# A change to a kernel

A Trainium2 kernel in raw Bass. Each change is traced through the code before it is run; then its result is given, and at the end why.

## The inputs

From the reference program:

~~~python
D_MODEL = 1024
BATCH = 1
SEQ = 256
DEPTH = 4
N_MIXERS = 3
N_MEM = 256
GRID_W = 64
HEAD_DIM = 64
ROPE_THETA = 10000.0
LN_EPS = 1e-5
RMS_EPS = 1e-6
MASK_VALUE = -1e30
FNET_GROUPS = 4
GQA_Q_HEADS = D_MODEL // HEAD_DIM
GQA_KV_HEADS = GQA_Q_HEADS // 4
Q_BLOCK = 128
DIL_PAIRS = ((128, 1), (512, 4), (2048, 16))
DIL_GROUPS = len(DIL_PAIRS)
DIL_HEADS = D_MODEL // HEAD_DIM
DIL_WIDTH = DIL_GROUPS * DIL_HEADS * HEAD_DIM
MEM_HEADS = 4
MEM_WIDTH = MEM_HEADS * HEAD_DIM
BRANCH_WIDTH = D_MODEL
INNER = BRANCH_WIDTH + MEM_WIDTH
TAIL = INNER + MEM_WIDTH
COLS_A = TAIL
COLS_B = GQA_Q_HEADS * HEAD_DIM + 2 * GQA_KV_HEADS * HEAD_DIM + TAIL
COLS_C = 3 * DIL_WIDTH + TAIL
N_LAYERS_A = (DEPTH + 2) // 3
N_LAYERS_B = (DEPTH + 1) // 3
N_LAYERS_C = DEPTH // 3
DEEPNORM_ALPHA = (2.0 * DEPTH) ** 0.25
DEEPNORM_BETA = (8.0 * DEPTH) ** -0.25
DEPTH_2 = 2
CHUNK = 128
D_MIX = D_MODEL
GMLP_HEADS = 4
GMLP_HEAD_DIM = 64
GMLP_W = GMLP_HEADS * GMLP_HEAD_DIM
SSD_HEADS = 6
def setup_inputs(seed=0):
    out = dict(first_inputs(seed))
    for name, value in second_inputs(seed + 1).items():
        if name != "x":
            out[name + "_2"] = value
    return out
def setup_inputs(seed=0):
    import zlib
    import numpy as np
    out = dict(_drawn_inputs(seed))
    spreads = {}
    factors = {'mem': 2.999,
     'w_mem_kv': 2.778,
     'q_norm_g': 8.0,
     'k_norm_g': 8.0,
     'gmlp_v_norm_g_2': 21.351,
     'gmlp_b_s_2': 8.0,
     'ssd_conv_b_2': 2.865,
     'ssd_norm_g_2': 4.023,
     'mla_q_norm_g_2': 8.0,
     'mla_kv_norm_g_2': 8.0,
     'final_norm_g_2': 22.465,
     'norm_mlp_g_2': 2.864}
    for name, (base, spread) in spreads.items():
        noise = np.random.default_rng([zlib.crc32(name.encode()), seed]).standard_normal(out[name].shape)
        drawn = base * np.exp(spread * noise) if base else spread * noise
        out[name] = __import__('jax').numpy.asarray(drawn.astype(out[name].dtype))
    for name, factor in factors.items():
        out[name] = (out[name] * factor).astype(out[name].dtype)
    return out
~~~

## The kernel

This version passes the check below. Parts that the changes do not touch are left out, as marked.

~~~python
from contextlib import ExitStack
import numpy as np
import concourse.bass as bass
from concourse import mybir
F32 = mybir.dt.float32
F32R = mybir.dt.float32r
I32 = mybir.dt.int32
ACT = mybir.ActivationFunctionType
ALU = mybir.AluOpType
AX = mybir.AxisListType
P = 128
S = 256
NB = S // P
D = 1024
KT = D // P
DH = 64
# ... lines 17 to 31 left out
UV = 512
SSD_H = 6
SSD_W = SSD_H * DH
# ... lines 35 to 39 left out
M_H = 6
D_FF = 4096
C_UV, C_Z, C_XBC = 0, UV, UV + SSD_W
# ... lines 43 to 48 left out
SPLIT_SLOTS = 3
# ... lines 50 to 54 left out
def constants():
# ... lines 56 to 66 left out
    upto = (i[:, None] <= i[None, :]).astype(np.float64)
# ... lines 68 to 78 left out
    rc, rs = rope(t // 64, DH // 2)
# ... lines 80 to 101 left out
def build(nc, A, out):
    _, n_kept = constants()
    with ExitStack() as ctx:
# ... lines 105 to 128 left out
        split_t = sb("split_t", [P, 2, 512])
        stat = sb("stat", [P, 512])
        ARENA = 9676
        arena = sb("arena", [P, ARENA])
        bank = [ctx.enter_context(nc.psum_tensor(f"bank{i}", [P, 512], F32)) for i in range(8)]
        def K(name):
            at, n = CONST_AT[name]
            return const[:, at:at + n]
# ... lines 137 to 142 left out
            def at(self, key):
                return self.order.setdefault(key, len(self.order) + 1)
            def after(self, key):
                return self.sem, self.at(key)
            def next(self, key):
                self.made += 1
                assert self.at(key) == self.made, (key, self.at(key), self.made)
                self.unit[key] = len(units) - 1
                return 1
        every = []
        product_done = Steps("product_done")
        act_read = Steps("act_read")
        dve_read = Steps("dve_read")
# ... lines 156 to 191 left out
        xbc_ready = Steps("xbc_ready")
        conv_done = Steps("conv_done")
# ... lines 194 to 204 left out
        vector_step = Steps("vector_step")
# ... lines 206 to 216 left out
        unit_done = {}
        open_unit = {}
# ... lines 219 to 253 left out
        zg = view(3200, NB, SSD_W)
        xbcT = view(4096, 5, S + 3)
        mqT = view(4096, M_H, S)
        xs = view(5632, NB, SSD_W)
        kvtok = view(6400, NB, 768)
        ktok = view(7936, NB, 576)
# ... lines 260 to 265 left out
        decay = const[:, tables_at:tables_at + NB * SSD_H * P].rearrange("p (i t) -> p i t", t=P)
        ws_raw = K("dilated_mask")[:, 0:512].rearrange("p (h s) -> p h s", h=4)
        wsT = K("dilated_mask")[:, 512:1024].rearrange("p (h t) -> p h t", h=4)
        b_tok = view(3968, P)
        x_dec = view(9292, SSD_W)
        assert CONST_AT["mla_cos"][0] >= tables_at + NB * SSD_H * P
        uv = gate[:, 0:4, :].rearrange("p a b -> p (a b)").rearrange("p (b n) -> p b n", b=NB)
        mkvT = gate[:, 4:10, :]
        conv = prob[:, :, :].rearrange("p a b -> p (a b)")[:, 0:1280].rearrange("p (t s) -> p t s", t=5)
        gf = gate[:, 0:4, :].rearrange("p a b -> p (a b)")
        def S_(at, n):
            return stat[:, at:at + n]
# ... lines 278 to 287 left out
        for nm, n in (("mix", 8), ("mlp", 8), ("conv_w", 20), ("conv_b", 5), ("cq", 3), ("ckv", 2), ("ssd", 3), ("bs", 4)):
            col_at[nm] = (n_b, n)
            n_b += 2 * n
        assert n_b == N_COL_B
        def col(nm, l):
            at, n = col_at[nm]
# ... lines 294 to 302 stand in the diff
        LAYERS = [("a", 0), ("b", 0), ("c", 0), ("a", 1)]
        LAYER_NAMES = [f"{k}{j}" for k, j in LAYERS] + [("d0", "mix")]
        BY_SCALAR = [(0, 0), (0, 1), (1, 1)]
        C_SECTIONS = [("qk", 0), ("v", 0), ("qk", 1), ("gates",), ("qk", 2), ("v", 1), ("qk", 3)]
        C_EARLY_GATES = (4, 0, 1, "qm")
# ... lines 308 to 316 left out
        C_BANK = {}
# ... lines 318 to 338 left out
        B_CHUNK_BANK = ((2, 3), (0, 2), (0, 1))
# ... lines 340 to 346 left out
        def _(pe):
            def unit(source):
                u = len(units)
                units.append(source)
                pe.wait_ge(w_split.sem, w_split.at(u))
                slot, (_, kts, n) = u % SPLIT_SLOTS, source
                return u, [w[:, slot, 0:kts * n].rearrange("p (k n) -> p k n", k=kts) for w in (w_hi, w_lo)]
            def mm3(o, lhs, rhs, start, stop):
                nc.tensor.matmul(o, lhs[0], rhs[0], start=start, stop=False)
                nc.tensor.matmul(o, lhs[0], rhs[1], start=False, stop=False)
                return nc.tensor.matmul(o, lhs[1], rhs[0], start=False, stop=stop)
            def hT(k, b=None):
                cols = slice(0, S) if b is None else slice(b * P, (b + 1) * P)
                return h_hi[:, k, cols], h_lo[:, k, cols]
# ... lines 361 to 393 left out
            def token_major(keys, banks, sources, act, reader=act_read, hidden=None, opened=True, closed=True):
                for b in range(NB):
                    if opened and banks[b] in left:
                        pe.wait_ge(*left[banks[b]])
                    left[banks[b]] = reader.after(keys[b])
                o = [bank[banks[b]] for b in range(NB)]
                k0 = 0
                for s, source in enumerate(sources):
                    u, w = unit(source)
                    _, kts, n = source
                    step = kts if hidden is None else 2
                    for k2, b in [(k2, b) for k2 in range(0, kts, step) for b in range(NB)]:
                        last_unit = s == len(sources) - 1
                        for k in range(k2, k2 + step):
                            if hidden is not None and b == 0 and k % 2 == 0:
                                pe.wait_ge(h_ready.sem, h_ready.at((hidden, (k0 + k) // 2)))
                            i = mm3(o[b][:, 0:n], act(k0 + k, b), [a[:, k, :] for a in w],
                                    opened and s == 0 and k == 0, closed and last_unit and k == kts - 1)
                        if k2 + step < kts:
                            continue
                        if last_unit and closed:
                            i.then_inc(product_done.sem, product_done.next(keys[b]))
                        elif b == NB - 1:
                            i.then_inc(product_done.sem, product_done.next(("unit", u)))
                    unit_done[u] = keys[NB - 1] if last_unit and closed else ("unit", u)
                    k0 += kts
# ... lines 420 to 444 left out
            def stream_tiles(L, added, n):
                for j in (2 * n, 2 * n + 1):
# ... lines 447 to 449 left out
                    for b in range(NB):
                        pe.wait_ge(dve_read.sem, dve_read.at((*added, n, b)))
# ... lines 452 to 478 left out
                        m.then_inc(product_done.sem, product_done.next(("unit", u)))
# ... lines 480 to 503 left out
            for li, (kind, j) in enumerate(LAYERS):
# ... lines 505 to 607 left out
                elif kind == "b":
                    w = A["w_in_b"][0]
                    def half_chunk(c, kh):
                        banks = B_CHUNK_BANK[c]
# ... lines 612 to 626 left out
                                    m.then_inc(product_done.sem, product_done.next(("unit", u)))
# ... lines 628 to 734 left out
                else:
                    w = A["w_in_c"][0]
                    def half_chunk(c, i):
                        g, kh = i // 2, i % 2
                        banks = [C_BANK["qk", c, g, b] for b in range(NB)]
# ... lines 740 to 755 left out
                                    m.then_inc(product_done.sem, product_done.next(("unit", u)))
                        unit_done[u] = (L, "p", c, g, 1) if kh == 1 else ("unit", u)
                    def half_values(vh, i):
                        g, kh = i // 2, i % 2
                        banks = [C_BANK["v", vh, g, b] for b in range(NB)]
                        u, (hi, lo) = unit(rows_of(w, kh * 512, 4, 2 * DIL_W + g * D + vh * 512, 512))
                        for b in range(NB):
# ... lines 763 to 770 left out
                            elif b == 1:
                                m.then_inc(product_done.sem, product_done.next(("unit", u)))
# ... lines 773 to 780 left out
                    def pair_scores(q):
# ... lines 782 to 794 left out
                        for n in range(2 if kind == "m" else 3):
                            for par in range(2):
# ... lines 797 to 800 left out
                                else:
                                    c0, c1, ks = ((0, S, slice(0, S)), (S, S + P, qs), (S + P, 512, qs))[n]
# ... lines 803 to 911 left out
            for j in range(4):
                pe.wait_ge(tiles_read.sem, tiles_read.at((L, "zt", j)))
                n = j // 2
                for b in range(NB):
# ... lines 916 to 925 left out
                    elif b == NB - 1:
                        i.then_inc(product_done.sem, product_done.next(("xt", j)))
            for l in range(2):
                L = f"d{l}"
                w = A["w_in_2"][l]
                if l == 1:
                    for n in range(2):
# ... lines 933 to 941 stand in the diff
                    left[b] = reader.after(key)
                    return bank[b]
                def channels(u, n):
                    feature_major((L, "xbc", u), XBC_BANK[u], rows_of(w, 0, KT, C_XBC + u * 256, n), hT, reader=xbc_scaled)
                def row_broadcast():
# ... lines 947 to 952 left out
                def turn_latents(t):
                    for b in range(NB):
                        pe.wait_ge(latent_normal.sem, latent_normal.at((L, "cq" if t < 2 else "ck", b)))
                    a, ks = (cqt[:, :, SSD_H:], ((0, 1), (2,))[t]) if t < 2 else (ckt, (0, 1))
                    transposes((L, "lt", t), LATENT_BANK[t], [a[:, b, k * P:(k + 1) * P] for k in ks for b in range(NB)], r_ready)
                def cumulated():
                    pe.wait_ge(steps_ready.sem, steps_ready.at((L, "dtA")))
                    o = taken(CUM_BANK, dve_read, (L, "cum"))
# ... lines 961 to 974 stand in the diff
                        for b in range(NB):
                            o = taken(QB_BANK[2 * n + b], act_read, (L, "qb", n, b))
                            for k in range(3):
                                if n + b == 0 and k % 2 == 0:
                                    pe.wait_ge(r_ready.sem, r_ready.at((L, "lt", k // 2)))
                                i = mm3(o[:, 0:288], rT(5 + k, b), [a[:, k, n * 288:(n + 1) * 288] for a in wq], k == 0, k == 2)
                            i.then_inc(product_done.sem, product_done.next((L, "qb", n, b)))
                    unit_done[u] = (L, "qb", 1, 1)
                def keys_values():
                    u, wkv = unit(rows_of(A["mla_w_kvb_2"][l], 0, 2, 0, 768))
                    pe.wait_ge(r_ready.sem, r_ready.at((L, "lt", 2)))
                    for n in range(2):
                        for b in range(NB):
                            o = taken(KV_BANK[2 * n + b], act_read, (L, "kv", n, b))
                            for k in range(2):
                                i = mm3(o[:, 0:384], rT(8 + k, b), [a[:, k, n * 384:(n + 1) * 384] for a in wkv], k == 0, k == 1)
                            i.then_inc(product_done.sem, product_done.next((L, "kv", n, b)))
                    unit_done[u] = (L, "kv", 1, 1)
                def turn_channels():
                    pe.wait_ge(xbc_ready.sem, xbc_ready.at(L))
# ... lines 995 to 1006 left out
                def spatial_weights():
                    pe.wait_ge(ws_loaded, 16 * (l + 1))
                    transposes((L, "wst"), WST_BANK, [ws_raw[:, h, :] for h in range(4)], dve_read)
# ... lines 1010 to 1041 left out
                def spatial():
                    pe.wait_ge(gmlp_ready.sem, gmlp_ready.at((L, "v")))
                    pe.wait_ge(dve_read.sem, dve_read.at((L, "wst")))
# ... lines 1045 to 1086 left out
                def mix_out(n, kh, bs=range(NB)):
# ... lines 1088 to 1096 left out
                    for k, b in steps:
# ... lines 1098 to 1105 left out
                        elif k == 3 and b == NB - 1:
                            i.then_inc(product_done.sem, product_done.next(("unit", u)))
# ... lines 1108 to 1112 left out
                proj("ck", CK_BANK, C_CKV, KVR)
                channels(0, 256)
                row_broadcast()
                turn_latents(0)
                turn_latents(1)
                channels(1, 256)
                turn_latents(2)
# ... lines 1120 to 1130 stand in the diff
                for h in range(M_H):
                    dve_read.at((L, "s", h))
                proj_half("uv", UV_BANK, C_UV, UV, 0)
                state()
                within_chunks()
# ... lines 1136 to 1238 left out
        def _(act):
            def round_unit(u):
                _, kts, n = units[u]
                act.wait_ge(w_loaded[u % RAW_SLOTS], 16 * sum(len(units[n][0].shape) - 2 for n in range(u % RAW_SLOTS, u + 1, RAW_SLOTS)))
                if u >= SPLIT_SLOTS:
                    act.wait_ge(product_done.sem, product_done.at(unit_done[u - SPLIT_SLOTS]))
                nc.scalar.activation(w_hi[:, u % SPLIT_SLOTS, 0:kts * n], w_raw[:, u % RAW_SLOTS, 0:kts * n], ACT.Copy).then_inc(w_rounded.sem, w_rounded.next(u))
            def round_weights(key, ahead=SPLIT_SLOTS):
                for u in range(w_rounded.made, min(N_UNITS, product_done.unit[key] + 1 + ahead)):
                    round_unit(u)
            def evac(key, dst, src, func=ACT.Copy, scale=1.0, bias=0.0, ahead=SPLIT_SLOTS):
                round_weights(key, ahead)
                act.wait_ge(product_done.sem, product_done.at(key))
                args = {} if func == ACT.Copy else {"bias": bias}
                nc.scalar.activation(dst, src, func, scale=scale, **args).then_inc(act_read.sem, act_read.next(key))
# ... lines 1254 to 1261 left out
            for j in range(4):
                act.wait_ge(product_done.sem, product_done.at(("mem", "t", j)))
                nc.scalar.activation(flat2(r_hi[:, 2 * j:2 * j + 2, :]), bank[4 + j][:, :], ACT.Copy).then_inc(split_hi.sem, split_hi.next(("mem", j)))
# ... lines 1265 to 1275 left out
            nc.scalar.activation(ident_r[:], ident, ACT.Copy).then_inc(tables_rounded.sem, tables_rounded.next(0))
            evac(("mem", "k"), flat2(mkT[:, :, :]), bank[4][:, :])
            evac(("mem", "v"), flat2(mv[:, :, :]), bank[5][:, :])
            for li, (kind, j) in enumerate(LAYERS):
# ... lines 1280 to 1282 left out
                if kind == "a":
                    def spectrum():
                        for g in range(4):
# ... lines 1286 to 1289 left out
                            nc.scalar.activation(spectra[:, 0, g, 1, :, :], o[:, :, P:0:-1], ACT.Copy).then_inc(spectrum_read.sem, spectrum_read.next((L, "f1", g, 0)))
# ... lines 1291 to 1392 left out
                else:
# ... lines 1394 to 1452 left out
                    def v_section(vh, turned, before):
                        for i in range(6):
                            heads("v", vh, i, turned=(turned, 2) if i == before else None)
                            if i % 2:
                                if (vh, i) == (1, 1):
                                    act.wait_ge(product_done.sem, product_done.at((L, "ao", 1)))
                                for b in range(NB):
# ... lines 1460 to 1462 left out
                                    nc.scalar.activation(cv[:, b, i // 2, :], bank[C_BANK["v", vh, i // 2, b]][:, :], ACT.Copy).then_inc(values_read.sem, values_read.next(key))
# ... lines 1464 to 1467 left out
                    for n, u in enumerate(C_EARLY_GATES):
                        heads("gates", n, turned=(1, 2) if n == 1 else None)
                        if u == "qm":
                            round_weights((L, "qm"), 1)
                            act.wait_ge(product_done.sem, product_done.at((L, "qm")))
                            nc.scalar.activation(flat2(c_qmT), bank[C_BANK["gates", n, 0]][:, :], ACT.Copy, scale=0.125).then_inc(gate_read.sem, gate_read.next((L, "qm")))
# ... lines 1474 to 1477 left out
                    nc.scalar.activation(flat2(gate[:, 8:10, :]), flat2(gate[:, 8:10, :]), ACT.Silu).then_inc(gate_ready.sem, gate_ready.next((L, "early")))
# ... lines 1479 to 1483 left out
                    nc.scalar.activation(flat2(gate[:, 4:6, :]), bank[2][:, :], ACT.Silu).then_inc(gate_read.sem, gate_read.next((L, "gate", 2)))
# ... lines 1485 to 1494 left out
                    nc.scalar.activation(flat2(gate[:, 6:8, :]), flat2(gate[:, 6:8, :]), ACT.Silu).then_inc(gate_ready.sem, gate_ready.next((L, "late")))
# ... lines 1496 to 1505 left out
            def row_squares(squares, a, total, key):
                if square_sum.made:
                    act.wait_ge(square_sum.sem, square_sum.made)
                nc.scalar.activation(squares, a, ACT.Square, accum_out=total).then_inc(square_sum.sem, square_sum.next(key))
# ... lines 1510 to 1512 left out
            for l in range(2):
# ... lines 1514 to 1523 left out
                else:
# ... lines 1525 to 1527 left out
                    for n in range(2):
                        for b in range(NB):
                            act.wait_ge(dve_read.sem, dve_read.at(("d0", "dn", n, b)))
                            half_squares(L, "mix", b, n)
                def half_chunk_read(nm, b, dst, src, func, scale=1.0):
                    evac((L, nm, b), dst, src, func, scale=scale, ahead=2 + b)
# ... lines 1534 to 1536 left out
                def pair_exp(p):
                    for h in (2 * p, 2 * p + 1):
# ... lines 1539 to 1541 left out
                        for b, (c0, c1) in enumerate(((0, P), (P, P + S))):
                            if b == 0:
                                act.wait_ge(row_max.sem, row_max.at((L, h)))
                            else:
                                act.wait_ge(dve_read.sem, dve_read.at((L, "s", h)))
# ... lines 1547 to 1560 left out
                def latent_squares(nm, a, c0, n, s0):
                    for b in range(NB):
                        act.wait_ge(act_read.sem, act_read.at((L, nm, b)))
# ... lines 1564 to 1570 left out
                for b in range(NB):
                    half_chunk_read("ck", b, ckt[:, b, :], bank[CK_BANK[b]][:, 0:KVR], ACT.Identity, S_(8 + b, 1))
                latent_squares("ck", ckt, 0, KV_RANK, 2)
                evac((L, "rms"), masked[:, 0, 0:S], bank[RMS_BANK][:, 0:S])
                latents_hi(0)
                latents_hi(1)
                round_weights((L, "xbc", 1))
                latents_hi(2)
# ... lines 1579 to 1613 stand in the diff
                for m in range(2):
                    ins = nc.scalar.activation(r_hi[:, 2 + m, :], bank[MIXER_BANK[0]][:, m * S:(m + 1) * S], ACT.Identity, scale=col("ssd", l)[:, m:m + 1])
                ins.then_inc(split_hi.sem, split_hi.next((L, "bt", 0)))
                act.wait_ge(product_done.sem, product_done.at((L, "bt", 1)))
                nc.scalar.activation(r_hi[:, 4, :], bank[MIXER_BANK[1]][:, 0:S], ACT.Identity, scale=col("ssd", l)[:, 2:3]).then_inc(split_hi.sem, split_hi.next((L, "bt", 1)))
                pair_exp(0)
                act.wait_ge(product_done.sem, product_done.at((L, "at")))
                nc.scalar.activation(flat2(r_hi[:, 0:2, :]), bank[GATING_BANK][:, :], ACT.Copy).then_inc(split_hi.sem, split_hi.next((L, "at")))
# ... lines 1622 to 1627 left out
                nc.scalar.activation(flat2(r_hi[:, 5:7, :]), bank[HEAD_BANK[0]][:, :], ACT.Copy).then_inc(split_hi.sem, split_hi.next((L, "co", 0)))
                pair_turned(2)
                act.wait_ge(product_done.sem, product_done.at((L, "co", 1)))
                nc.scalar.activation(r_hi[:, 7, :], bank[HEAD_BANK[1]][:, 0:S], ACT.Copy).then_inc(split_hi.sem, split_hi.next((L, "co", 1)))
# ... lines 1632 to 1635 left out
                for n in range(2):
                    for b in range(NB):
                        act.wait_ge(dve_read.sem, dve_read.at((L, "wo", n, b)))
# ... lines 1639 to 1654 left out
            for n in range(2):
                for b in range(NB):
                    act.wait_ge(dve_read.sem, dve_read.at(("d1", "dn", n, b)))
                    half_squares("end", "end", b, n)
        @block.vector
        def _(dve):
            v = nc.vector
            def weights(key, ahead=SPLIT_SLOTS - 1):
                for u in range(w_split.made, min(N_UNITS, product_done.unit[key] + 1 + ahead)):
                    _, kts, n = units[u]
                    s, m = u % SPLIT_SLOTS, kts * n
                    dve.wait_ge(w_rounded.sem, w_rounded.at(u))
                    v.tensor_tensor(w_lo[:, s, 0:m], w_raw[:, u % RAW_SLOTS, 0:m], w_hi[:, s, 0:m].bitcast(F32), ALU.subtract)\
                        .then_inc(w_split.sem, w_split.next(u))
            def product(key, ahead=SPLIT_SLOTS - 1):
                weights(key, ahead)
                dve.wait_ge(product_done.sem, product_done.at(key))
# ... lines 1672 to 1680 left out
            MUL, ADD, SUB = ALU.mult, ALU.add, ALU.subtract
# ... lines 1682 to 1741 left out
            def normal_half(L, src):
                v.tensor_scalar(z[:, 1, 0:512], src, S_(154, 1), S_(9, 1), SUB, MUL).then_inc(rows_normal_v.sem, rows_normal_v.next(L))
            def gated(L, j, key, src, parts=range(3), ahead=SPLIT_SLOTS - 1):
                t, pair = split_t[:, 0, :], slice(2 * j, 2 * j + 2)
                for part in parts:
# ... lines 1747 to 1752 left out
                    else:
                        dve.wait_ge(gated_hi.sem, gated_hi.at((L, j)))
                        v.tensor_tensor(flat2(r_lo[:, pair, :]), t, flat2(r_hi[:, pair, :]).bitcast(F32), SUB).then_inc(r_ready.sem, r_ready.next((L, j)))
# ... lines 1756 to 1777 left out
            v.tensor_tensor(flat2(dft_lo[:, :, :]), const_once, flat2(dft_hi[:, :, :]).bitcast(F32), SUB).then_inc(tables_split.sem, tables_split.next("lo"))
            for li, (kind, j) in enumerate(LAYERS):
# ... lines 1780 to 1898 left out
                else:
# ... lines 1900 to 1928 left out
                    def pair_max(q):
                        kind, _, b = C_PAIRS[q]
                        for par in range(2):
# ... lines 1932 to 1936 left out
                            else:
                                if q >= 2:
                                    product((L, "t", q - 2, par), 0)
                                v.tensor_tensor_reduce(out=c_slot(q, par), in0=bank[4 + par][:, :], in1=mask[:, b, :], scale=-1.0,
                                                       scalar=BIG, op0=ADD, op1=ALU.min, accum_out=S_(16 + 4 * sl, 1)).then_inc(dve_read.sem, dve_read.next((L, "s", q, par)))
# ... lines 1942 to 2000 left out
            def add_rows(key, n, b, o, factor=None):
# ... lines 2002 to 2004 left out
                ins.then_inc(dve_read.sem, dve_read.next(key))
# ... lines 2006 to 2012 left out
            for l in range(2):
# ... lines 2014 to 2016 left out
                def latent(i, nm, a, c0, n):
                    for b in range(NB):
                        dve.wait_ge(square_sum.sem, square_sum.at((L, nm, b)))
                    ts(S_(104 + 2 * i, 2), S_(44 + 2 * i, 2), 1.0 / n, 1e-6, MUL, ADD)
                    rsqrt(S_(108 + 2 * i, 2), S_(104 + 2 * i, 2), S_(112 + 2 * i, 2))
                    for b in range(NB):
                        v.tensor_scalar(a[:, b, c0:c0 + n], a[:, b, c0:c0 + n], S_(108 + 2 * i + b, 1), None, MUL).then_inc(latent_normal.sem, latent_normal.next((L, nm, b)))
# ... lines 2024 to 2031 left out
                def softplus():
# ... lines 2033 to 2041 left out
                    stt(q, q, 1.0, w1, ADD, MUL)
                    ts(val, val, 0.0, None, ALU.max)
                    stt(dt, q, 2.0, val, MUL, ADD)
                    v.tensor_tensor(S_(64, 12).rearrange("p (b h) -> p b h", b=NB), dt.rearrange("p (b h) -> p b h", b=NB), a_neg[:, l, :].unsqueeze(1).to_broadcast([P, NB, SSD_H]), MUL).then_inc(steps_ready.sem, steps_ready.next((L, "dtA")))
                    dve.wait_ge(steps_ready.sem, steps_ready.made)
                kr, kt_, ku = S_(320, 64), S_(384, 64), ckt[:, :, KV_RANK:KVR]
                cos_m = K("mla_cos").rearrange("p (b d) -> p b d", b=NB)
# ... lines 2049 to 2054 stand in the diff
                    tt(kr, kr, kt_, ADD)
                def scale_channels(u, n):
                    product((L, "xbc", u), 1)
                    dve.wait_ge(act_read.sem, act_read.at((L, "rms")))
                    v.tensor_tensor(xbcT[:, 2 * u:2 * u + n, 3:3 + S], bank[XBC_BANK[u]][:, 0:n * S].rearrange("p (t s) -> p t s", t=n),
                                    masked[:, 0, 0:S].unsqueeze(1).to_broadcast([P, n, S]), MUL).then_inc(xbc_scaled.sem, xbc_scaled.next((L, "xbc", u)))
                cw, cb = col("conv_w", l), col("conv_b", l)
                def convolve(u, tiles):
                    dve.wait_ge(xbc_scaled.sem, xbc_scaled.at((L, "xbc", u)))
                    done = {}
                    for k in (3, 0, 1, 2):
                        for t in tiles:
                            if k == 3:
                                ins = v.tensor_scalar(conv[:, t, :], xbcT[:, t, 3:3 + S], cw[:, 15 + t:16 + t], cb[:, t:t + 1], MUL, ADD)
                            else:
                                dve.wait_ge(vector_step.sem, done[t])
                                ins = v.scalar_tensor_tensor(conv[:, t, :], xbcT[:, t, k:k + S], cw[:, 5 * k + t:5 * k + t + 1], conv[:, t, :], MUL, ADD)
                            if (t, k) == (4, 2):
                                ins.then_inc(conv_done.sem, conv_done.next(L))
                            else:
                                ins.then_inc(vector_step.sem, vector_step.next(vector_step.made))
                                done[t] = vector_step.made
                    dve.wait_ge(vector_step.sem, vector_step.made)
                gains = [col("cq", l)[:, k:k + 1] for k in range(3)] + [col("ckv", l)[:, k:k + 1] for k in range(2)]
                def latents_lo(t):
                    dve.wait_ge(split_hi.sem, split_hi.at((L, "lt", t)))
                    for m in range(1 if t == 1 else 2):
                        k = (0, 2, 3)[t] + m
                        ins = v.scalar_tensor_tensor(r_lo[:, 5 + k, :], bank[LATENT_BANK[t]][:, m * S:(m + 1) * S], gains[k],
                                                     r_hi[:, 5 + k, :].bitcast(F32), MUL, SUB)
                    ins.then_inc(r_ready.sem, r_ready.next((L, "lt", t)))
                cum = S_(464, 24)
                def cumulated():
                    product((L, "cum"))
                    v.tensor_copy(cum, bank[CUM_BANK][:, 0:24]).then_inc(dve_read.sem, dve_read.next((L, "cum")))
                    dve.wait_ge(dve_read.sem, dve_read.made)
# ... lines 2091 to 2104 stand in the diff
                            dve.wait_ge(act_read.sem, act_read.at((L, "qb", n, b)))
                    rot = split_t[:, 0, 0:384].rearrange("p (b h d) -> p b h d", b=NB, h=M_H)
                    qr = [qtok[:, b, :].rearrange("p (h d) -> p h d", h=M_H)[:, :, DH:M_QK] for b in range(NB)]
                    for b in range(NB):
                        for r in range(2):
                            ins = v.tensor_tensor(rot[:, b, :, 16 * r:16 * r + 16], qr[b][:, :, 16 - 16 * r:32 - 16 * r],
                                                  sin_m[:, b, 16 * r:16 * r + 16].unsqueeze(1).to_broadcast([P, M_H, 16]), MUL)
# ... lines 2112 to 2115 left out
                    for b in range(NB):
                        ins = v.tensor_tensor(qr[b], qr[b], rot[:, b, :, :], ADD)
                    ins.then_inc(roped.sem, roped.next((L, "q")))
                def build_keys():
                    for n in range(2):
                        for b in range(NB):
# ... lines 2122 to 2128 stand in the diff
                    dve.wait_ge(exp_small.sem, exp_small.at((L, "end")))
                    tt(S_(490, 6), S_(136, 6), dt[:, 0:6], MUL)
                    dve.wait_ge(act_read.sem, act_read.at((L, "xs", 0)))
                    v.tensor_tensor(x_dec.rearrange("p (h d) -> p h d", h=SSD_H), xs[:, 0, :].rearrange("p (h d) -> p h d", h=SSD_H), S_(490, 6).unsqueeze(2).to_broadcast([P, SSD_H, DH]), MUL).then_inc(state_in.sem, state_in.next(L))
                def skip_rows():
                    for c in range(NB):
                        dve.wait_ge(act_read.sem, act_read.at((L, "xs", c)))
                        ins = v.tensor_tensor(y_b[:, c, :].rearrange("p (h d) -> p h d", h=SSD_H), xs[:, c, :].rearrange("p (h d) -> p h d", h=SSD_H),
                                              d_skip[:, l, :].unsqueeze(2).to_broadcast([P, SSD_H, DH]), MUL)
                    link(ins)
                def chunk_weights():
                    product((L, "cb", 1), 1)
                    for c in range(NB):
                        for g in range(2):
                            dve.wait_ge(exp_seg.sem, exp_seg.at((L, c, g)))
                            for h in range(3):
                                i = c * SSD_H + 3 * g + h
                                ins = v.scalar_tensor_tensor(decay[:, i, :], decay[:, i, :], dt[:, i:i + 1],
                                                             bank[CB_BANK][:, g * S + c * P:g * S + (c + 1) * P], MUL, MUL)
                            ins.then_inc(decay_ready.sem, decay_ready.next((L, c, g)))
                def spatial_weights():
                    product((L, "wst"), 1)
                    v.tensor_tensor(wsT, bank[WST_BANK][:, :].rearrange("p (h t) -> p h t", h=4), K("upto").unsqueeze(1).to_broadcast([P, 4, P]), MUL).then_inc(dve_read.sem, dve_read.next((L, "wst")))
                yf = flat2(y_b)
                def state_rows():
                    t3 = split_t[:, 0, 0:SSD_W]
                    for c in range(NB):
                        product((L, "yd", c), 1)
                        v.tensor_tensor(y_b[:, c, :], y_b[:, c, :], bank[YD_BANK[c]][:, 0:SSD_W], ADD).then_inc(state_read.sem, state_read.next((L, "yd", c)))
                    product((L, "yo", 1), 1)
                    for g in range(2):
                        v.tensor_tensor(t3[:, 192 * g:192 * g + 192].rearrange("p (h d) -> p h d", h=3),
                                        bank[YO_BANK][:, 192 * g:192 * g + 192].rearrange("p (h d) -> p h d", h=3),
                                        S_(142 + 3 * g, 3).unsqueeze(2).to_broadcast([P, 3, DH]), MUL).then_inc(state_read.sem, state_read.next((L, "yo", g)))
                    dve.wait_ge(state_read.sem, state_read.made)
                    tt(y_b[:, 1, :], y_b[:, 1, :], t3, ADD)
                    for b in range(NB):
                        dve.wait_ge(act_read.sem, act_read.at((L, "z", b)))
                    v.tensor_tensor(yf, yf, flat2(zg), MUL).then_inc(z_gated.sem, z_gated.next(L))
                def spatial_norm():
                    for b in range(NB):
                        dve.wait_ge(square_sum.sem, square_sum.at((L, "uv", b)))
# ... lines 2171 to 2181 left out
                        ins = v.scalar_tensor_tensor(uu, og[:, k, :, :], col("bs", l)[:, k:k + 1], uu, ADD, MUL)
                    ins.then_inc(gating_read.sem, gating_read.next((L, "gm")))
                def mixer_norm():
# ... lines 2185 to 2188 left out
                    v.tensor_tensor(y4, y4, S_(500, 4).unsqueeze(2).to_broadcast([P, 4, 192]), MUL).then_inc(mixer_out.sem, mixer_out.next((L, "b")))
                def split_lo(key, dst, src, hi, flow, gain=None):
                    dve.wait_ge(split_hi.sem, split_hi.at(key))
                    if gain is None:
                        v.tensor_tensor(dst, src, hi.bitcast(F32), SUB).then_inc(flow.sem, flow.next(key))
# ... lines 2194 to 2198 left out
                def pair_max(p):
                    for h in (2 * p, 2 * p + 1):
                        product((L, "s", h), 0)
                        o = bank[4 + h % 2]
                        for b, (c0, c1) in enumerate(((0, P), (P, P + S))):
# ... lines 2204 to 2209 left out
                            if b == 1:
                                ins.then_inc(dve_read.sem, dve_read.next((L, "s", h)))
# ... lines 2212 to 2228 left out
                    ts(row[:, 652:664], row[:, 652:664], -1.0, None, MUL)
                link(v.memset(xbcT[:, :, 0:3], 0.0))
                step_inputs()
                weights((L, "ck", 1), 1)
                latent(0, "cq", cqt, SSD_H, Q_RANK)
# ... lines 2234 to 2265 stand in the diff
                pair_max(0)
                gains = [col("ssd", l)[:, k:k + 1] for k in range(3)]
                split_lo((L, "bt", 0), flat2(r_lo[:, 2:4, :]), bank[MIXER_BANK[0]][:, :], flat2(r_hi[:, 2:4, :]), r_ready, gains[0:2])
                split_lo((L, "bt", 1), r_lo[:, 4, :], bank[MIXER_BANK[1]][:, 0:S], r_hi[:, 4, :], r_ready, gains[2:3])
                spatial_gate()
# ... lines 2271 to 2288 left out
                for e in range(8):
                    for u in range(2):
# ... lines 2291 to 2295 left out
                        v.tensor_tensor(flat2(r_lo[:, t0:t0 + 2, :]), f, flat2(r_hi[:, t0:t0 + 2, :]).bitcast(F32), SUB).then_inc(r_ready.sem, r_ready.next((L, "up", e, u)))
# ... lines 2297 to 2323 left out
~~~

## The check

Each version is built for the chip and then run in the instruction-level simulator with its race detector on. The run must end, and the outputs must be finite and agree with the reference within bounds. A version can fail by a data race, a semaphore race, a deadlock, NaN or inf, wrong values, a read of memory that it has not written, or a refusal by the build. The simulator fills memory that was never written with NaN and refuses most reads of bytes that still belong to an earlier tile.

## Change 1, to the kernel above

~~~diff
--- before.py
+++ after.py
@@ -294,9 +294,9 @@
             return col_b[:, at + l * n:at + (l + 1) * n]
         ROW_A_DMAS, ROW_B_DMAS = 4, 8 + 6
         CQ_BANK, CK_BANK, XBC_BANK, RMS_BANK, LATENT_BANK = (4, 5), (6, 7), (0, 1, 2), 3, (4, 5, 6)
-        CUM_BANK, QB_BANK, RC_BANK, KV_BANK, Z_BANK = 7, (3, 4, 5, 0), (1, 2, 6, 7), (3, 4, 5, 0), (1, 2)
-        XS_BANK, CB_BANK, WST_BANK, UV_BANK, ST_BANK, YD_BANK, YO_BANK = (6, 7), 3, 0, (4, 5), 6, (7, 1), 2
-        QT_BANK, KT_BANK, GATING_BANK, MIXER_BANK, HEAD_BANK, MLA_TURN_BANK = (0, 3, 0), (6, 7, 6), 1, (2, 3), (3, 6), (6, 7)
+        CUM_BANK, QB_BANK, RC_BANK, KV_BANK, Z_BANK = 7, (3, 4, 5, 0), (1, 2, 6), (3, 4, 5, 0), (7, 3)
+        XS_BANK, CB_BANK, WST_BANK, UV_BANK, ST_BANK, YD_BANK, YO_BANK = (4, 5), 0, 6, (1, 2), 4, (5, 0), 4
+        QT_BANK, KT_BANK, GATING_BANK, MIXER_BANK, HEAD_BANK, MLA_TURN_BANK = (7, 6, 7), (3, 0, 3), 0, (1, 2), (3, 6), (6, 7)
         block = ctx.enter_context(nc.Block())
         def rows_of(w, k0, kts, c0, n):
             return w[k0:k0 + kts * P, c0:c0 + n].rearrange("(k p) n -> p k n", p=P), kts, n
@@ -933,9 +933,20 @@
                         stream_tiles((L, "mix"), ("d0", "dn"), n)
                 def proj(nm, banks, c0, n, hidden=None):
                     token_major([(L, nm, b) for b in range(NB)], banks, [rows_of(w, kh * 512, 4, c0, n) for kh in range(2)], hT, hidden=hidden)
-                def proj_half(nm, banks, c0, n, kh):
-                    token_major([(L, nm, b) for b in range(NB)], banks, [rows_of(w, kh * 512, 4, c0, n)],
-                                lambda k, b: hT(4 * kh + k, b), opened=kh == 0, closed=kh == 1)
+                def proj_half(nm, banks, c0, n, kh, bs=range(NB)):
+                    if bs[0] == 0:
+                        open_unit[L, nm, kh] = unit(rows_of(w, kh * 512, 4, c0, n))
+                    u, ws = open_unit[L, nm, kh]
+                    for b in bs:
+                        if kh == 0:
+                            taken(banks[b], act_read, (L, nm, b))
+                        for k in range(4):
+                            i = mm3(bank[banks[b]][:, 0:n], hT(4 * kh + k, b), [a[:, k, :] for a in ws], kh + k == 0, kh == 1 and k == 3)
+                        if kh == 1:
+                            i.then_inc(product_done.sem, product_done.next((L, nm, b)))
+                        elif b == NB - 1:
+                            i.then_inc(product_done.sem, product_done.next(("unit", u)))
+                    unit_done[u] = (L, nm, NB - 1) if kh == 1 else ("unit", u)
                 def taken(b, reader, key):
                     if b in left:
                         pe.wait_ge(*left[b])
@@ -961,14 +972,13 @@
                     nc.tensor.matmul(o[:, 0:12], K("upto"), S_(64, 12), start=True, stop=True)
                     nc.tensor.matmul(o[:, 12:24], K("ones"), S_(64, 12), start=True, stop=True).then_inc(product_done.sem, product_done.next((L, "cum")))
                 def decay_rows():
-                    for c in range(NB):
-                        for g in range(2):
-                            o = taken(RC_BANK[2 * c + g], dve_read, (L, "rc", c, g))
-                            for h in range(3):
-                                at = 64 + c * SSD_H + 3 * g + h
-                                i = nc.tensor.matmul(o[:, h * P:(h + 1) * P], stat[:, at:at + 1].to_broadcast([P, P]), K("upto"),
-                                                     start=True, stop=True)
-                            i.then_inc(product_done.sem, product_done.next((L, "rc", c, g)))
+                    for q in range(3):
+                        o = taken(RC_BANK[q], dve_read, (L, "rc", q))
+                        for h in range(4):
+                            at = 64 + 4 * q + h
+                            i = nc.tensor.matmul(o[:, h * P:(h + 1) * P], stat[:, at:at + 1].to_broadcast([P, P]), K("upto"),
+                                                 start=True, stop=True)
+                        i.then_inc(product_done.sem, product_done.next((L, "rc", q)))
                 def queries():
                     u, wq = unit(rows_of(A["mla_w_qb_2"][l], 0, 3, 0, 576))
                     for n in range(2):
@@ -1120,11 +1130,15 @@
                 channels(2, 128)
                 cumulated()
                 queries()
+                keys_values()
+                for key in (("z", 0), ("xs", 0), ("xs", 1)):
+                    act_read.at((L, *key))
+                proj_half("z", Z_BANK, C_Z, SSD_W, 0)
                 decay_rows()
-                keys_values()
-                proj("z", Z_BANK, C_Z, SSD_W)
+                proj_half("z", Z_BANK, C_Z, SSD_W, 1, (0,))
                 turn_channels()
                 inputs_outputs()
+                proj_half("z", Z_BANK, C_Z, SSD_W, 1, (1,))
                 spatial_weights()
                 for key in ("st", ("qt", 0), ("kt", 0)):
                     act_read.at((L, key) if key == "st" else (L, *key))
@@ -1579,35 +1593,37 @@
                 for n in range(2):
                     for b in range(NB):
                         evac((L, "qb", n, b), qtok[:, b, n * 288:(n + 1) * 288], bank[QB_BANK[2 * n + b]][:, 0:288], ahead=2 + n * b)
+                for n in range(2):
+                    for b in range(NB):
+                        key, o = (L, "kv", n, b), bank[KV_BANK[2 * n + b]][:, 0:384].rearrange("p (h d) -> p h d", h=3)
+                        round_weights(key, 2 + n * b)
+                        act.wait_ge(product_done.sem, product_done.at(key))
+                        nc.scalar.activation(ktok[:, b, n * 288:(n + 1) * 288].rearrange("p (h d) -> p h d", h=3)[:, :, 0:DH], o[:, :, 0:DH], ACT.Copy)
+                        nc.scalar.activation(kvtok[:, b, n * 384:(n + 1) * 384].rearrange("p (h d) -> p h d", h=3)[:, :, DH:P], o[:, :, DH:P], ACT.Copy).then_inc(act_read.sem, act_read.next(key))
+                act.wait_ge(conv_done.sem, conv_done.at(L))
+                nc.scalar.activation(xbcT[:, :, 3:3 + S], conv, ACT.Silu).then_inc(xbc_ready.sem, xbc_ready.next(L))
+                half_chunk_read("z", 0, zg[:, 0, :], bank[Z_BANK[0]][:, 0:SSD_W], ACT.Silu, S_(8, 1))
+                act.wait_ge(product_done.sem, product_done.at((L, "xs", 0)))
+                nc.scalar.activation(b_tok, bank[XS_BANK[0]][:, SSD_W:512], ACT.Copy)
+                nc.scalar.activation(xs[:, 0, :], bank[XS_BANK[0]][:, 0:SSD_W], ACT.Copy).then_inc(act_read.sem, act_read.next((L, "xs", 0)))
+                evac((L, "xs", 1), xs[:, 1, :], bank[XS_BANK[1]][:, 0:SSD_W], ahead=2)
                 act.wait_ge(steps_in.sem, steps_in.at((L, "end")))
                 nc.scalar.activation(S_(136, 12), S_(124, 12), ACT.Exp).then_inc(exp_small.sem, exp_small.next((L, "end")))
                 for c in range(NB):
+                    act.wait_ge(dve_read.sem, dve_read.at((L, "rc", c + 1)))
                     for g in range(2):
-                        act.wait_ge(dve_read.sem, dve_read.at((L, "rc", c, g)))
                         d3 = decay[:, c * SSD_H + 3 * g:c * SSD_H + 3 * g + 3, :]
                         nc.scalar.activation(d3, d3, ACT.Exp).then_inc(exp_seg.sem, exp_seg.next((L, c, g)))
-                for n in range(2):
-                    for b in range(NB):
-                        evac((L, "kv", n, b), kvtok[:, b, n * 384:(n + 1) * 384], bank[KV_BANK[2 * n + b]][:, 0:384], ahead=2 + n * b)
-                act.wait_ge(conv_done.sem, conv_done.at(L))
-                nc.scalar.activation(xbcT[:, :, 3:3 + S], conv, ACT.Silu).then_inc(xbc_ready.sem, xbc_ready.next(L))
-                for b in range(NB):
-                    half_chunk_read("z", b, zg[:, b, :], bank[Z_BANK[b]][:, 0:SSD_W], ACT.Silu, S_(8 + b, 1))
-                act.wait_ge(product_done.sem, product_done.at((L, "xs", 0)))
-                nc.scalar.activation(b_tok, bank[XS_BANK[0]][:, SSD_W:512], ACT.Copy)
-                nc.scalar.activation(xs[:, 0, :], bank[XS_BANK[0]][:, 0:SSD_W], ACT.Copy).then_inc(act_read.sem, act_read.next((L, "xs", 0)))
-                evac((L, "xs", 1), xs[:, 1, :], bank[XS_BANK[1]][:, 0:SSD_W])
+                half_chunk_read("z", 1, zg[:, 1, :], bank[Z_BANK[1]][:, 0:SSD_W], ACT.Silu, S_(9, 1))
                 evac((L, "st"), st_sb, bank[ST_BANK][:, 0:192])
                 head_tiles(0)
-                half_chunk_read("uv", 0, uv[:, 0, :], bank[UV_BANK[0]][:, :], ACT.Gelu_apprx_tanh, S_(8, 1))
-                act.wait_ge(act_read.sem, act_read.at((L, "uv", 0)))
-                row_squares(split_t[:, 1, 0:256], uv[:, 0, 256:512], S_(48, 1), (L, "uv", 0))
                 act.wait_ge(z_gated.sem, z_gated.at(L))
                 for g in range(4):
                     row_squares(split_t[:, 1, 0:192], flat2(y_b)[:, 192 * g:192 * g + 192], S_(496 + g, 1), (L, "y", g))
-                half_chunk_read("uv", 1, uv[:, 1, :], bank[UV_BANK[1]][:, :], ACT.Gelu_apprx_tanh, S_(9, 1))
-                act.wait_ge(act_read.sem, act_read.at((L, "uv", 1)))
-                row_squares(split_t[:, 1, 0:256], uv[:, 1, 256:512], S_(49, 1), (L, "uv", 1))
+                for b in range(NB):
+                    half_chunk_read("uv", b, uv[:, b, :], bank[UV_BANK[b]][:, :], ACT.Gelu_apprx_tanh, S_(8 + b, 1))
+                    act.wait_ge(act_read.sem, act_read.at((L, "uv", b)))
+                    row_squares(split_t[:, 1, 0:256], uv[:, b, 256:512], S_(48 + b, 1), (L, "uv", b))
                 head_tiles(1)
                 head_tiles(2)
                 act.wait_ge(product_done.sem, product_done.at((L, "bt", 0)))
@@ -2049,6 +2065,8 @@
                 sin_m = K("mla_sin").rearrange("p (b d) -> p b d", b=NB)
                 kr3, kt3 = kr.rearrange("p (b d) -> p b d", b=NB), kt_.rearrange("p (b d) -> p b d", b=NB)
                 def rope_key():
+                    for b in range(NB):
+                        dve.wait_ge(act_read.sem, act_read.at((L, "ck", b)))
                     tt(kr3, ku, cos_m, MUL)
                     for r in range(2):
                         tt(kt3[:, :, 16 * r:16 * r + 16], ku[:, :, 16 - 16 * r:32 - 16 * r], sin_m[:, :, 16 * r:16 * r + 16], MUL)
@@ -2091,14 +2109,13 @@
                     v.tensor_copy(S_(130, 6), cum[:, 6:12])
                     v.tensor_tensor(S_(124, 6), cum[:, 12:18], cum[:, 0:6], SUB).then_inc(steps_in.sem, steps_in.next((L, "end")))
                 def decay_exponents():
-                    for c in range(NB):
-                        for g in range(2):
-                            product((L, "rc", c, g), 1)
-                            for h in range(3):
-                                i = c * SSD_H + 3 * g + h
-                                ins = v.scalar_tensor_tensor(decay[:, i, :], bank[RC_BANK[2 * c + g]][:, h * P:(h + 1) * P], cum[:, i:i + 1],
-                                                             K("future_st"), SUB, ADD)
-                            ins.then_inc(dve_read.sem, dve_read.next((L, "rc", c, g)))
+                    for q in range(3):
+                        product((L, "rc", q), 1)
+                        for h in range(4):
+                            i = 4 * q + h
+                            ins = v.scalar_tensor_tensor(decay[:, i, :], bank[RC_BANK[q]][:, h * P:(h + 1) * P], cum[:, i:i + 1],
+                                                         K("future_st"), SUB, ADD)
+                        ins.then_inc(dve_read.sem, dve_read.next((L, "rc", q)))
                 def rope_queries():
                     for n in range(2):
                         for b in range(NB):
@@ -2122,7 +2139,6 @@
                             dve.wait_ge(act_read.sem, act_read.at((L, "kv", n, b)))
                     for b in range(NB):
                         kk = ktok[:, b, :].rearrange("p (h d) -> p h d", h=M_H)
-                        v.tensor_copy(kk[:, :, 0:DH], kvtok[:, b, :].rearrange("p (h d) -> p h d", h=M_H)[:, :, 0:DH])
                         ins = v.tensor_copy(kk[:, :, DH:M_QK], kr3[:, b, :].unsqueeze(1).to_broadcast([P, M_H, M_ROPE]))
                     ins.then_inc(roped.sem, roped.next((L, "k")))
                 def chunk_inputs():
@@ -2234,32 +2250,32 @@
                 weights((L, "ck", 1), 2)
                 softplus()
                 weights((L, "ck", 1), 3)
+                rope_key()
                 latent(1, "ck", ckt, 0, KV_RANK)
                 scale_channels(0, 2)
                 latents_lo(0)
                 latents_lo(1)
                 weights((L, "xbc", 0), 3)
-                convolve(0, (0, 1))
                 scale_channels(1, 2)
                 latents_lo(2)
+                scale_channels(2, 1)
                 weights((L, "xbc", 1), 3)
                 cumulated()
+                convolve(0, (0, 1))
+                weights((L, "kv", 1, 1), 1)
                 convolve(1, (2, 3))
-                scale_channels(2, 1)
-                weights((L, "kv", 1, 1), 1)
+                weights((L, "kv", 1, 1), 2)
+                convolve(2, (4,))
                 decay_exponents()
-                convolve(2, (4,))
-                weights((L, "kv", 1, 1), 2)
-                rope_key()
+                weights((L, "z", 0), 1)
+                chunk_inputs()
+                skip_rows()
+                chunk_weights()
+                weights((L, "z", 1), 2)
+                spatial_weights()
+                state_rows()
                 rope_queries()
                 build_keys()
-                weights((L, "z", 1), 1)
-                chunk_inputs()
-                skip_rows()
-                spatial_weights()
-                chunk_weights()
-                weights((L, "z", 1), 2)
-                state_rows()
                 weights((L, "uv", 1), 1)
                 mixer_norm()
                 spatial_norm()
~~~

### Trace

1. The hunks in order:
   - Bank table: RC shrinks to (1,2,6). Z, XS, CB, WST, UV, ST, YD, YO, QT, KT, GATING and MIXER all move.
   - `proj_half`: gains `bs`, keeps its unit in `open_unit`, and takes banks through `taken`.
   - `decay_rows`: three products of four rows, keys `("rc", q)`.
   - PE order: keys_values, z half 0, decay_rows, z half 1 for b=0, turn_channels, inputs_outputs, z half 1 for b=1. Three `act_read` keys are registered early.
   - Scalar queue: kv evacuation moves up and writes `ktok` directly. The z rows are split around xs and the exps. The y squares now come before uv.
   - `rope_key`: two new waits. `decay_exponents` in fours. `build_keys` loses one copy.
   - Vector order: rope_key, scale_channels(2), cumulated and the convolutions move. rope_queries and build_keys go after state_rows.

2. Counter order. `next` asserts `self.at(key) == self.made`, so does the order in which PE registers `act_read` keys match the Scalar order?
   - PE: four qb, four kv, then z0, xs0, xs1 from the early loop, then z1 from `taken(banks[b], act_read, (L, nm, b))`. After that come st, qt0, kt0, then uv0, uv1 from `proj_half("uv", ..., 0)`.
   - Scalar: qb, kv (n outer, b inner), z0, xs0, xs1, z1, st, head_tiles(0), uv0, uv1. The two agree.
   - `dve_read`: cum, rc0, rc1, rc2, wst, then s. Vector makes cum, rc0–2, wst, with pair_max later. This agrees.
   - `square_sum` is numbered by the Scalar block, apart from any unseen earlier mention, so y0–3, uv0, uv1 is consistent.

3. Weight units. Call them q=u, kv=u+1, z halves u+2 and u+3, uv halves u+4 and u+5. The sequence is unchanged, since decay_rows opens no unit.
   - Scalar at qb(0,0), ahead 2: rounds to u+2. At qb(1,1), ahead 3: rounds u+3 and waits for `unit_done[u]` = qb(1,1), already issued on PE.
   - kv(1,1), ahead 3: rounds u+4, waiting for kv(1,1).
   - z0, ahead 2: its `unit` is u+3, so it rounds u+5, which waits for `("unit", u+2)`. z half 0 increments that when b is NB-1.
   - xs1, ahead 2: also stops at u+5. The old default of 3 would have reached u+6, which needs `(L,"z",1)`; PE issues that after xs without needing Scalar past kv, so neither form blocks.
   - z1, ahead 3: rounds u+6 after `(L,"z",1)`.
   - Vector: `weights(kv11, 1)` splits u+2, `weights(kv11, 2)` splits u+3, `weights(z0, 1)` u+4, `weights(z1, 2)` u+5, `weights(uv1, 1)` u+6. Each rounding precedes the Scalar wait that could depend on it.

4. PE bank waits, walked through `left`.
   - qb takes 3, 4, 5, 0 (rms, lt0, lt1, xbc0 readers). kv takes the same four and waits for the qb evacuations.
   - z0 takes 7 (cum read). z1 takes 3 and waits for kv(0,0), which Scalar now reads directly after qb.
   - rc takes 1, 2, 6: readers xbc1, xbc2, lt2. Vector has issued scale_channels(2) before cumulated, so all are reachable.
   - xs takes 4, 5 after kv(0,1) and kv(1,0). cb takes 0 after kv(1,1). wst takes 6 after rc2.
   - uv takes 1, 2 after rc0, rc1. st takes 4 after xs0. yd takes 5 and 0 after xs1 and the cb reader. yo takes 4 after st.
   - Every reader is issued on its own queue before anything that needs the new tenant.

5. Accumulation with z open. Bank 7 and bank 3 hold half a z sum while rc, xs and cb run. The Trainium skill's PSUM page says a `first_mm` clears bits over its own bank and quadrants only. Those products use banks 1, 2, 6, 4, 5, 0, so the sums survive. `kh + k == 0` starts only the first matmul. The rc products share a bank over four disjoint 128-column ranges, each start and stop, 512 columns in all; nothing accumulates there.

6. Scalar against Vector: is there a cycle?
   - Scalar's Silu of conv waits for `conv_done`. Vector reaches convolve(2) after splits that need only qb(1,1) and earlier.
   - Then z0, xs0, xs1, exp_small (steps_in comes from cumulated).
   - The decay exps wait for rc(c+1). For c=0 indices 0–5 are needed and rc1 covers up to 7; for c=1 indices 6–11 are needed and rc2 covers 11. Vector's writes of 8–11 do not touch 0–5.
   - Vector's chunk_weights waits for cb and exp_seg, both ahead of z1 on their queues. This chain runs.

7. state_rows before rope_queries. Scalar waits in head_tiles(0) for transposes that need `roped`. Vector must first pass state_rows, which needs yd and yo. yo needs st_sb, which Scalar evacuates before head_tiles(0). mixer_norm needs the y squares, after head_tiles(0); rope_queries and build_keys precede mixer_norm. One link is not printed: whether PE issues the first head transposes ahead of yo (lines 1136–1238). In that order PE would wait for `roped` while Vector waits for yo. The printed part has state() and within_chunks() issued first, so this stays an open risk.

8. Shared scratch. `t3` and `rot` are both `split_t[:, 0, 0:384]`. state_rows reads t3 in `tt(y_b[:, 1, :], ...)`, which waits on `vector_step` for its own completion, and the later yf product and rope writes follow on the same Vector queue. rot is written after that wait. Scalar's squares use `split_t[:, 1]`, elsewhere.

9. ktok. Who writes columns 0:64 of each head? Scalar: `ktok[:, b, n*288:(n+1)*288]` as three heads of 96, from three heads of 128 in PSUM. The shapes match. The increment sits on the second activation of the pair, and the Scalar queue is FIFO. build_keys still waits for all four kv keys before `roped`, so transposes see both parts. The K half of `kvtok` is no longer written. Printed readers took that half only in the removed copy; other readers stand in left-out lines.

10. rope_key early. It reads `ckt[:, :, KV_RANK:KVR]`, evacuated under ("ck", b), and waits for both. latent(1) scales only columns 0:KV_RANK. If `ckt` shared bytes with `ktok` (the view of `ckt` is not printed), latents_lo(2) follows rope_key on Vector and its `r_ready` gates keys_values. The result columns 320–447 of `stat` have no other printed writer before build_keys.

11. Late banks. KT[1], YD[1] and GATING all use bank 0. A kt1 issued after the gating product would wait for spatial_gate, which follows pair_max(0). Scalar takes head_tiles(1) and (2) before the mixer tiles, which suggests the transposes come first; the PE lines are left out.

12. Weighing. No printed line gives a fault. Counters, units, bank waits, accumulation and the exp coverage all close. The riskiest new access is Scalar's write to `ktok`, closed by `dve.wait_ge(act_read.sem, act_read.at((L, "kv", n, b)))` ahead of `roped`. The remaining danger is a deadlock through the unseen PE order of head transposes against yo and gating. The forecast is a pass.

Verdict before the run: it passes the check (chance of passing: 76 in 100).

### Result

The version passed the check.

## Why change 1 passed

A near version failed with a data race:

~~~text
RaceCondition: Single-core race (core 0)
READ(arena) without proper synchronization with prior op WRITE(arena) which is Activation instruction #459, but this READ is only synchronized with Activation instructions through #458.
Prior Instruction I-10247 : ACT Activation wait:S[product_done]>=373 out=[dt.float32@arena_set+9004:[[9676, 128], [1, 288]]] in=[dt.float32@bank7_set:[[512, 128], [1, 288]], 0, dt.float32@stat_set+9:[[512, 128], [1, 1]], 0] func=ActivationFunctionType.Identity  update:S[act_read]++1
[cut]
~~~

From that version to this one:

~~~diff
--- before.py
+++ after.py
@@ -2066,4 +2066,6 @@
                 kr3, kt3 = kr.rearrange("p (b d) -> p b d", b=NB), kt_.rearrange("p (b d) -> p b d", b=NB)
                 def rope_key():
+                    for b in range(NB):
+                        dve.wait_ge(act_read.sem, act_read.at((L, "ck", b)))
                     tt(kr3, ku, cos_m, MUL)
                     for r in range(2):
~~~

The move of `rope_key()` to before `latent(1, "ck", ckt, 0, KV_RANK)` was the easiest place to break. Its operand `ku` is `ckt[:, :, KV_RANK:KVR]`, which the Scalar queue writes in the "ck" evacuations. In the starting kernel `rope_key()` came after that `latent` call. `latent` waits for `square_sum`, and `latent_squares` waits for `act_read` of both "ck" keys first, so the old place inherited the order. The new place does not; `dve.wait_ge(act_read.sem, act_read.at((L, "ck", b)))` supplies it for both b.

The near version lacks only that loop. Its message names the write: bank7 is `CK_BANK[1]`, stat+9 is `S_(9, 1)`, 288 columns, updating `act_read`, so it is ("ck", 1). The message cuts the reader; it is likely the first `tt` of `rope_key`. Synchronisation reached #458, one short of #459. Likely #458 is the last weight rounding that `evac` issues before that activation, awaited through `weights((L, "ck", 1), 3)`.

The rule comes from the message: a read must be synchronised with the write itself, not with the instruction before it.

The early place is also useful. With row 1 at 9004, `ckt` likely starts at 8716, while `ktok` spans 7936 to 9088 and Scalar now writes it directly. `latents_lo(2)`, later on Vector, gates `keys_values`.

On a chip. No chip run of this version is shown, and a pass in the simulator leaves that open.

The trace in hindsight. The forecast was right. Step 10 decided it: it noted that `rope_key` reads the "ck" evacuation and "waits for both". It left the overlap of `ckt` and `ktok` conditional; the address in the message makes it likely real, and the order through `r_ready` holds.

Step 5 is false in "Bank 7 and bank 3 hold half a z sum while rc, xs and cb run": bank 7 is closed by `proj_half("z", Z_BANK, C_Z, SSD_W, 1, (0,))` before `turn_channels()`, so after that only bank 3 is open.

Step 3 is false in "without needing Scalar past kv": ahead of the second z row PE issues `turn_channels()`, which waits for `xbc_ready`, and Scalar increments that in the Silu after the kv evacuations. That Silu comes before xs1 on the Scalar queue, so the step's conclusion stands.

Step 12 ranked the `ktok` write as riskiest; the near run shows the `ckt` read was.

Steps 7, 9 and 11 rested on left-out lines. The pass settles their doubts in the simulator: no deadlock, and no failure from the unwritten half of `kvtok`. Step 8 rested on the wait inside `tt` for reuse of `split_t`.

To carry over. When a reader moves ahead of a call whose waits used to order it behind its producer, check that it is still ordered behind it, by a wait on the producer's own increment or on a later one that covers it, as `square_sum` did in the old place. A wait on an instruction issued just before the producer on the same queue is not enough.
